# A change to a kernel

A Trainium2 kernel in raw Bass. Each change is traced through the code before it is run; then its result is given, and at the end why.

## The inputs

From the reference program:

~~~python
D_MODEL = 1024
BATCH = 1
SEQ = 512
DEPTH = 1
DEC_BATCH = 8
DEC_SEQ = 8
PAST_LEN = 1024
PAGE_SIZE = 128
N_META = 16
HEAD_DIM = 64
N_HEADS = D_MODEL // 128
N_KV = N_HEADS // 4
Q_PER_KV = N_HEADS // N_KV
WINDOW = 128
ATT_BLOCK = 128
GLA_HEADS = 4
GLA_DK = D_MODEL // 2
GLA_DV = D_MODEL
GLA_HK = GLA_DK // GLA_HEADS
GLA_HV = GLA_DV // GLA_HEADS
GLA_RANK = 16
GLA_TAU = 16.0
GLA_CHUNK = 64
N_GROUPS = 4
EXP_PER_GROUP = 8
N_EXPERTS = N_GROUPS * EXP_PER_GROUP
TOP_K = 2
D_EXPERT = D_MODEL // 4
DN_ALPHA = (2.0 * DEPTH) ** 0.25
DN_BETA = (8.0 * DEPTH) ** -0.25
EPS = 1e-5
IN_WIDTHS = (N_HEADS * HEAD_DIM, N_KV * HEAD_DIM, N_KV * HEAD_DIM, GLA_DK, GLA_DK, GLA_DV, GLA_RANK, GLA_DV, 2 * D_MODEL)
kernel_name = "hybrid_swa_gla_hmoe_decoder_step"
~~~

The reference program's inputs, by name, type and shape:

~~~text
x_prompt: float32 [1, 512, 1024]
x_sample: float32 [8, 8, 1024]
state_swa_k: float32 [1, 8, 128, 2, 64]
state_swa_v: float32 [1, 8, 128, 2, 64]
state_gla: float32 [1, 8, 4, 128, 256]
meta_tokens: float32 [16, 1024]
ln_emb_g: float32 [1024]
ln_emb_b: float32 [1024]
w_in: float32 [1, 1024, 5904]
b_gate: float32 [1, 2048]
attn_sink: float32 [1, 8]
w_alpha2: float32 [1, 16, 512]
b_alpha: float32 [1, 512]
gla_norm_g: float32 [1, 1024]
w_attn_br: float32 [1, 512, 1024]
w_gla_br: float32 [1, 1024, 1024]
w_out: float32 [1, 1024, 1024]
ln1_g: float32 [1, 1024]
ln1_b: float32 [1, 1024]
w_router_group: float32 [1, 1024, 4]
b_router_group: float32 [1, 4]
w_router_expert: float32 [1, 1024, 32]
b_router_expert: float32 [1, 32]
w_exp_gate: float32 [1, 32, 1024, 256]
w_exp_up: float32 [1, 32, 1024, 256]
w_exp_down: float32 [1, 32, 256, 1024]
ln2_g: float32 [1, 1024]
ln2_b: float32 [1, 1024]
~~~

## The kernel

This version passes the check below. Parts that the changes do not touch are left out, as marked.

~~~python
import concourse.bass as bass
from concourse import mybir
from contextlib import ExitStack
P = 128
D = 1024
KC = D // P
SEQ, NB_S, T_S, N_META = 512, 8, 8, 16
NS = NB_S * T_S
TQ = SEQ + NS
T = TQ + N_META
TILES = 5
ROWS = [P, P, P, P, NS]
ROWS_ALL = [P, P, P, P, NS + N_META]
HQ = TQ // 2
HA = T // 2
HEADS, N_KV, HD, WINDOW = 8, 2, 64, 128
GH, HK, HV = 4, 128, 256
CH = 64
NCH = SEQ // CH
RANK = 16
N_EXP, N_GRP, EPG, F = 32, 4, 8, 256
EPS = 1e-5
ALPHA = 2.0 ** 0.25
C_Q, C_K, C_V, C_GQ, C_GK, C_GV, C_GA, C_GR, C_GATE = 0, 512, 640, 768, 1280, 1792, 2816, 2832, 3856
MAX_PAIRS = 25
FIXED = 15
NSLOT = 3
# ... lines 28 to 34 stand in the diff
PLACE = [0, 1, 2, 4, 3, 5]
CONST = {}
_at = 0
for _n, _w in (("ident", 128), ("tri", 128), ("ones", 128), ("scan", T), ("bias", 2048), ("sbias", 272),
               ("cmask", 64), ("smask", 64), ("bmask", 8), ("i4", 4), ("i8", 8), ("i4v", 20), ("inval", 10), ("restart", 160), ("vals", 20), ("pid", 1), ("plow", 1), ("eid", 32), ("e31", 32), ("evens", 9),
               ("iota", 128)):
    CONST[_n] = (_at, _w)
    _at += _w
CONST_W = _at
VEC = {}
_at = 0
for _n, _w in (("sink", 8), ("ssink", 2), ("balpha", 4), ("bgate", 16), ("normg", 8), ("brout", 36), ("embg", 8), ("embb", 8), ("ln1g", 8), ("ln1b", 8)):
    VEC[_n] = (_at, _w)
    _at += _w
VEC_W = _at
UNITS = [("p", j, pair) for j in range(4) for pair in range(4)] + [("s", bg, kv) for bg in range(2) for kv in range(2)]
BETWEEN = [(x, i) for x in (2, 3) for i in range(TILES)]
SU_ORDER = (0, 2, 1, 3)
def beside_states(g):
    return [("gr", t, x) for t in (g - 1, g + 3) for x in range(2)] if g else [("gv", 1, i) for i in range(TILES)]
def job_order():
    o = []
    for i in range(TILES):
        o += [(("hT", i, 0), "A"), (("hT", i, 1), "V")]
        if i == 2:
            o.append((("q", 0, 0), "A"))
    o += [(("q", t, x), "A") for t, x in ((1, 0), (0, 1), (1, 1))]
    o += [(("ga", x), "V") for x in range(2)]
# ... lines 63 to 100 left out
    for i in range(TILES + 1):
        if i < TILES:
            o.append((("mix", 0, i), "V"))
        if i >= 2:
            o.append((("rt", i - 2), "V"))
# ... lines 106 to 109 left out
    o.append((("rt", TILES - 1), "V"))
# ... lines 111 to 118 left out
def layout():
    at = {}
    top = 0
    for n, w in (("const", CONST_W), ("vec", VEC_W), ("lng", D), ("lnb", D), ("wrt", KC * 36), ("small", 256),
                 ("ring", (RING + 2) * SLOT), ("hT", KC * T), ("gq", GH * TQ), ("gk", GH * T), ("gv", TILES * D),
# ... lines 124 to 147 left out
    GU, DN, mid = KC * 512 * 4, 2 * D * 4, at["ring"] + 4 * 4 * SLOT
    for x, n in ((0, 0), (GU, 1), (3 * GU, 2)):
        at[f"wgu{n}"] = mid + x
# ... lines 151 to 156 left out
    at["wgu4"], at["onepair"] = at["osb"], at["osb"] + GU
    assert at["onepair"] + 4 * 10 * 3 * COLS <= at["R"]
# ... lines 159 to 162 left out
    at["XT"] = at["rowhot"] = at["const"] + 4 * CONST["bias"][0]
    assert at["XT"] % 32 == 0 and at["rowhot"] + 4 * 10 * P <= at["const"] + 4 * CONST["cmask"][0]
# ... lines 165 to 168 left out
def decoder_kernel(nc, A, O):
# ... lines 170 to 172 left out
    INDEX = {k: n for n, (k, _) in enumerate(ORDER)}
    DRAINER = dict(ORDER)
    DRAINS = {}
    for eng in "AV":
        for n, k in enumerate([k for k, e in ORDER if e == eng]):
# ... lines 178 to 180 left out
    CHUNKS = [n for n, _ in LAST_USE]
    AT = layout()
    ctx = ExitStack()
    with ctx:
        arena_base = -(-nc.sbuf_base // 32) * 32
        ctx.enter_context(nc.sbuf_tensor("arena", [P, AT["end"] // 4], f32))
        views = []
        def sb(name, shape, dt=f32):
            n = 1
            for x in shape[1:]:
                n *= x
            views.append(name)
            ap = nc.alloc_sbuf_tensor_at(f"{name}_{len(views)}", [P, n], dt, offset=arena_base + AT[name])[:, :]
            if len(shape) == 3:
                ap = ap.rearrange("p (a b) -> p a b", b=shape[2])
            if len(shape) == 4:
                ap = ap.rearrange("p (a b c) -> p a b c", b=shape[2], c=shape[3])
            return ap
        def rounded(name, shape):
            return sb(name, shape, f32r)
        def sem(name):
            return ctx.enter_context(nc.semaphore(name))
        const = sb("const", [P, CONST_W])
        vec = sb("vec", [P, VEC_W])
        def cst(n):
            return const[:, CONST[n][0]:CONST[n][0] + CONST[n][1]]
        def vc(n):
            return vec[:, VEC[n][0]:VEC[n][0] + VEC[n][1]]
        ident, tri, ones = cst("ident"), cst("tri"), cst("ones")
        bias = cst("bias").rearrange("p (h k c) -> p h k c", h=4, k=2)
        sbias = cst("sbias").rearrange("p (k c) -> p k c", k=2)
        lng, lnb = sb("lng", [P, D]), sb("lnb", [P, D])
        wrt = sb("wrt", [P, KC, 36])
        small = sb("small", [P, 256])
        ring = sb("ring", [P, RING + 2, SLOT])
        hx = sb("osb", [P, KC, T])
        ring_r = rounded("ring", [P, RING + 2, SLOT])
        hT_hi, hT_lo = rounded("hT", [P, KC, T]), rounded("osb", [P, KC, T])
        lo_r, lo_ln = rounded("hlo_r", [P, 5, T]), rounded("hlo_ln", [P, 3, T])
        gq, gk = sb("gq", [P, GH, TQ]), sb("gk", [P, GH, T])
        gq_flat = sb("gq", [P, GH * TQ])
        sg = sb("gq", [P, 8, TQ])
        gv = sb("gv", [P, TILES, D])
        yg_hi, yg_lo = rounded("gv", [P, 8, TQ]), rounded("gq", [P, 8, TQ])
        h, osb, mixT = sb("gv", [P, TILES, D]), sb("osb", [P, TILES, D]), sb("osb", [P, 8, TQ])
        h1T = sb("h1T", [P, 8, TQ])
        yaT = sb("yaT", [P, 4, TQ])
        ya_hi, ya_lo = rounded("ya_hi", [P, 4, TQ]), rounded("yaT", [P, 4, TQ])
        qs = sb("qs", [P, NB_S, 4 * T_S])
        qT, kT, v, vm = sb("qT", [P, 4, SEQ]), sb("kT", [P, T]), sb("v", [P, TILES, P]), sb("vm", [P, P])
        vn, ktok = sb("vn", [P, 8, P]), sb("ktok", [P, 2, P])
        gaT = sb("gaT", [P, T])
        dx, dt_, den = sb("dx", [P, 2, T]), sb("dt", [P, 2, T]), sb("den", [P, 2, T])
        S, PT = sb("S", [P, 3, 512]), sb("PT", [P, 3, 4 * P])
        sbk, sbv, kbT = sb("sbk", [P, 8, P]), sb("sbv", [P, 8, P]), sb("kbT", [P, 8, P])
        stat = sb("stat", [P, 3, 16])
        kem, am = sb("kem", [P, 2, 5, P]), sb("am", [P, 2, 4 * P + NS])
        Sp, s0, kes = sb("Sp", [P, 9, 256]), sb("s0", [P, 8, 256]), sb("kes", [P, 8, P])
        qz, junk = sb("qz", [P, 576]), sb("junk", [P, 256])
        sgA, sgB = sb("sgA", [P, 4, HQ]), sb("sgB", [P, 4, HQ])
        h1 = sb("h1", [P, TILES, D])
        fin, em = small[:, 0:68].rearrange("p (g c) -> p g c", c=17), small[:, 68:104].rearrange("p (g c) -> p g c", c=9)
        ss, rr = small[:, 104:124], small[:, 124:144]
        bst = small[:, 144:144 + 60].rearrange("p (i c) -> p i c", c=12)
        mv = small[:, 204:214].rearrange("p (i c) -> p i c", c=2)
        rstd = small[:, 214:224]
        epsc = small[:, 224:226]
        wgu = [[sb(f"wgu{2 * n + a}", [P, 2, KC, F]) for a in range(2)] for n in range(NSLOT)]
# ... lines 249 to 254 stand in the diff
        w2 = ctx.enter_context(nc.sbuf_tensor("w2", [RANK, GH * HK], f32))
        y0, y1, junk2 = sb("y0", [P, TILES, D]), sb("y1", [P, TILES, D]), sb("junk2", [P, D])
        lst = ctx.enter_context(nc.sbuf_tensor("lst", [1, 132], i32))
        idx = ctx.enter_context(nc.sbuf_tensor("idx", [P, 2, 2], i32))
        wsel = ctx.enter_context(nc.sbuf_tensor("wsel", [P, 1], f32))
        rs_off = [0]
        rs_base = sb("rs", [P, 4 * TQ])
        def scratch(n):
            o = rs_off[0]
            rs_off[0] += n
            assert rs_off[0] <= 4 * TQ
            return rs_base[:, o:o + n]
        R = {}
        for n, w in (("lg", 5 * 36), ("gmax", 5), ("gt", 20), ("gmin", 5), ("goh", 20), ("eg", 20), ("gsum", 5),
                     ("pr", 160), ("ein", 40), ("m1", 5), ("t8", 40), ("mn", 5), ("oh1", 40), ("oh2", 40), ("m2", 5),
                     ("ex", 5), ("w1", 5), ("M12", 320), ("M", 160), ("cnt", 32), ("nt", 32), ("inc", 32), ("C", 160), ("V", 160),
                     ("t320", 320), ("e10", 10), ("p10", 10), ("slot", 10), ("pair", 10), ("val", 30),
                     ("hot", 10 * COLS), ("eg1", 1), ("t9", 9), ("n9", 1)):
            R[n] = scratch(w)
        psum = [ctx.enter_context(nc.psum_tensor(f"bank{n}", [P, 512], f32)) for n in range(NBANK)]
        last_bank = psum[NBANK - 1]
        def bank(key):
            return psum[INDEX[key] % NBANK]
        h_d = nc.dram_tensor("h_spill", [TILES * P, D], f32, kind="Internal").ap()
        h1_d = nc.dram_tensor("h1_rows", [TQ, D], f32, kind="Internal").ap()
        y_d = nc.dram_tensor("expert_rows", [2 * TQ, D], f32, kind="Internal").ap()
        w2_in = sem("w2_in")
        h_scaled = sem("h_scaled")
# ... lines 283 to 320 left out
        rows_moved = sem("rows_moved")
        max_ready = sem("max_ready")
        p_exp = sem("p_exp")
        p_norm = sem("p_norm")
        s0_in = sem("s0_in")
        s0_out = sem("s0_out")
        sp_out = sem("sp_out")
        kes_ready = sem("kes_ready")
        ss_ready = sem("ss_ready")
        rms_ready = sem("rms_ready")
        sp_final = sem("sp_final")
        s0_final = sem("s0_final")
        y_norm = sem("y_norm")
        h1_ready = sem("h1_ready")
        h1_stored = sem("h1_stored")
        rt_exp_in = sem("rt_exp_in")
        rt_exp = sem("rt_exp")
        mask_ready = sem("mask_ready")
        h1_normal = sem("h1_normal")
        pool_held = sem("pool_held")
        hot_ready = sem("hot_ready")
        tb_ready = sem("tb_ready")
        ids_ready = sem("ids_ready")
        list_ready = sem("list_ready")
        wg_in = [sem(f"wg_in{n}") for n in range(NSLOT)]
        wd_in = [sem(f"wd_in{n}") for n in range(NSLOT)]
        gu_full = [sem(f"gu_full{n}") for n in range(NSLOT)]
        dn_full = [sem(f"dn_full{n}") for n in range(NSLOT)]
# ... lines 349 to 354 stand in the diff
        silu_done, act_done, at_done = sem("silu_done"), sem("act_done"), sem("at_done")
        w_ready = sem("w_ready")
        y_rows = sem("y_rows")
        y_back = [sem(f"y_back{i}") for i in range(TILES)]
        y_out = sem("y_out")
        out_done = sem("out_done")
        y_ready = sem("y_ready")
        loop_done = sem("loop_done")
        OUTS = [0]
        block = ctx.enter_context(nc.Block())
        def wait_job(eng, key):
            eng.wait_ge(act_drained if DRAINER[key] == "A" else dve_drained, DRAINS[key])
        def wait_inputs(eng):
            for i in range(TILES):
                eng.wait_ge(x_in[i], 32 if i == TILES - 1 else 16)
        def wait_full(eng, key):
            eng.wait_ge(psum_full, INDEX[key] + 1)
        def chunk_parts(n):
            slot = ring[:, PLACE[CHUNKS.index(n) % RING], :]
            w_in = A["w_in"][0].rearrange("(k p) n -> p k n", p=P)
            place = slot.rearrange("p (k n) -> p k n", n=256)
            y = int(n[-1]) if n[-1].isdigit() else 0
            x = 256 * y
            if n[0] == "q":
                return place, [(place, A["w_q"].rearrange("(k p) n -> p k n", p=P)[:, :, x:x + 256])]
            if n == "ga":
                place = slot[:, 0:KC * RANK].rearrange("p (k n) -> p k n", n=RANK)
# ... lines 382 to 395 left out
        def flat(n):
            w = KC * RANK if n == "ga" else 4 * 256 if n[:3] == "brA" else SLOT
            c, high = PLACE[CHUNKS.index(n) % RING], PLACE[RING + CHUNKS.index(n) % 2]
            return ring[:, c, 0:w], ring_r[:, c, 0:w], ring_r[:, high, 0:w]
        def parts(n):
            w = RANK if n == "ga" else 256
            _, low, high = flat(n)
# ... lines 403 to 406 left out
        def use(g, n):
            return (g % n, g // n) if isinstance(g, int) else (FIXED % n, g + (FIXED // n - FIXED))
        def x_place(g):
            return (g % NX, g // NX) if isinstance(g, int) else (FIXED % NX, g + (FIXED // NX - FIXED))
        def y_place(g):
            return (g % NY, g // NY) if isinstance(g, int) else (FIXED % NY, g + (FIXED // NY - FIXED))
        def wait_y_free(eng, g):
            n, k = y_place(g)
            if not isinstance(g, int) or k:
                eng.wait_ge(y_sent[n], k * 16)
        def wo(x, kc):
            return wo_places[x][kc // 4][:, kc % 4 * 512:kc % 4 * 512 + 512]
        def wait_chunk(eng, n):
            c = CHUNKS.index(n)
            total = sum(len(chunk_parts(m)[1]) for k, m in enumerate(CHUNKS[:c + 1]) if k % RING == c % RING)
            eng.wait_ge(wchunk[c % RING], 16 * total)
        @block.sync
        def _(sp):
            def wo_half_in(x):
                w = A["w_out"][0].rearrange("(k p) n -> p k n", p=P)[:, :, 512 * x:512 * x + 512]
                for i in range(2):
                    sp.dma_start(wo_places[x][i].rearrange("p (k n) -> p k n", n=512), w[:, 4 * i:4 * i + 4, :])\
                      .then_inc(wo_in[x], 16)
            sp.dma_start(const[:, 0:384], A["const"][:, 0:384]).then_inc(const_in, 16)
            sp.dma_start(vec, A["vec"]).then_inc(const_in, 16)
            for c, n in enumerate(CHUNKS):
                if c == 0:
                    sp.wait_ge(x_in[2], 16)
                if c == 2:
                    wait_inputs(sp)
                if c >= RING:
                    wait_full(sp, LAST_USE[c - RING][1])
                for place, src in chunk_parts(n)[1]:
                    sp.dma_start(place, src).then_inc(wchunk[c % RING], 16)
                if n == "q1":
                    sp.dma_start(const[:, 384:CONST_W], A["const"][:, 384:CONST_W]).then_inc(tables_in, 16)
            wait_full(sp, ("gB", 7, 1))
            wo_half_in(0)
            wait_full(sp, ("bA", 7, 1))
            wo_half_in(1)
            def gate_up_in(e, n, a):
                for half, w in enumerate(("w_exp_gate", "w_exp_up")):
                    sp.dma_start(wgu[n][a][:, half], A[w][0][e, :, :].rearrange("e (p k) f -> p (e k) f", p=P))\
                      .then_inc(wg_in[n], 16)
            def down_in(e, n, a):
                sp.dma_start(wd[n][a][:, :, :], A["w_exp_down"][0][e, :, :].rearrange("e (p k) n -> p (e k) n", p=P))\
                  .then_inc(wd_in[n], 16)
            def expert(g, a):
                return slice(2 * g + a, 2 * g + a + 1)
            wait_full(sp, ("bB", 7, 1))
            sp.wait_ge(h_back, 16 * TILES)
            for a in range(2):
                gate_up_in(expert(0, a), 0, a)
            for a in range(2):
                down_in(expert(0, a), 0, a)
            gate_up_in(expert(1, 0), 1, 0)
            down_in(expert(1, 0), 1, 0)
            wait_full(sp, ("mix", 1, TILES - 1))
            gate_up_in(expert(1, 1), 1, 1)
            down_in(expert(1, 1), 1, 1)
            gate_up_in(expert(2, 0), 2, 0)
            down_in(expert(2, 0), 2, 0)
# ... lines 469 to 474 stand in the diff
                for a in range(2):
                    gate_up_in(experts[a], n, a)
            def pair_down_in(g, experts):
                n, k = use(g, NSLOT)
# ... lines 479 to 486 stand in the diff
            sp.wait_ge(list_ready, 1)
            pairs = sp.value_load(lst[0:1, 128:129], min_val=FIXED + 1, max_val=MAX_PAIRS)
            with sp.Fori(FIXED, pairs) as g:
                both = [bass.ds(sp.value_load(lst[0:1, bass.ds(g * 2 + a, 1)], min_val=0, max_val=N_EXP - 1), 1)
                        for a in range(2)]
                pair_gate_up_in(g, both)
                pair_down_in(g, both)
            sp.wait_ge(loop_done, 1)
            for i in range(TILES):
                r = ROWS[i]
                sp.dma_start(y0[0:r, i, :], y_d[i * P:i * P + r, :]).then_inc(y_back[i], 16)
                sp.dma_start(y1[0:r, i, :], y_d[TQ + i * P:TQ + i * P + r, :]).then_inc(y_back[i], 16)
            for i in range(TILES):
                sp.wait_ge(y_ready, i + 1)
                dst = O[0][0, i * P:i * P + P, :] if i < 4 else O[1].rearrange("b t d -> (b t) d")
                sp.dma_start(dst, y0[0:ROWS[i], i, :]).then_inc(y_out, 16)
            sp.wait_ge(y_out, 16 * TILES)
        @block.gpsimd
        def _(pool):
            wait_inputs(pool)
            pool.dma_start(w2[:, :], A["w_alpha2"][0]).then_inc(w2_in, 16)
            pool.dma_start(lng, A["ln_emb_g"].partition_broadcast(P)).then_inc(ln_in, 16)
            pool.dma_start(lnb, A["ln_emb_b"].partition_broadcast(P)).then_inc(ln_in, 16)
            for i in range(TILES):
                cols = slice(i * P, i * P + ROWS_ALL[i])
                pool.wait_ge(h_hi2, i + 1)
                pool.tensor_tensor(hT_lo[:, 4:8, cols], hx[:, 4:8, cols], hT_hi[:, 4:8, cols], ALU.subtract)\
# ... lines 514 to 564 left out
            def hold(g):
                if not isinstance(g, int):
                    pool.sem_inc(pool_held, 1)
            def gather(g, rows):
                n, _ = x_place(g)
# ... lines 570 to 572 left out
            def send(g, rows):
                n, _ = y_place(g)
# ... lines 575 to 604 left out
        def _(act):
            chain = [0]
            def link(ins):
                chain[0] += 1
                ins.then_inc(act_chain, 1)
                act.wait_ge(act_chain, chain[0])
# ... lines 611 to 637 left out
            def high(n):
# ... lines 639 to 642 left out
                src, _, dst = flat(n)
                act.activation(dst, src, ACT.Copy).then_inc(w_hi, 1)
            def turned(i):
                r = ROWS_ALL[i]
                cols = slice(i * P, i * P + r)
# ... lines 648 to 800 left out
            for i in range(TILES):
                cols = slice(i * P, i * P + ROWS[i])
# ... lines 803 to 844 left out
            def silu(g):
                n, k = use(g, NSLOT)
                act.wait_ge(gu_full[n], k + 1)
                if not isinstance(g, int) or g:
# ... lines 849 to 877 left out
        def _(dve):
            chain = [0]
            def link(ins):
                chain[0] += 1
                ins.then_inc(dve_chain, 1)
                dve.wait_ge(dve_chain, chain[0])
# ... lines 884 to 888 left out
            def normalise(n, buf, i, r):
                dve.wait_ge(ln_std, (i + 2) // 2 if n == 0 else 3 + i + 1)
                link(dve.reciprocal(rstd[0:r, i:i + 1], rstd[0:r, 5 + i:6 + i]))
                return dve.tensor_scalar(buf[0:r, i, :], buf[0:r, i, :], mv[0:r, i, 0:1], rstd[0:r, i:i + 1],
                                         ALU.subtract, ALU.mult)
# ... lines 894 to 914 left out
            def low(n):
                dve.wait_ge(w_hi, CHUNKS.index(n) + 1)
                src, dst, high = flat(n)
                dve.tensor_tensor(dst, src, high, ALU.subtract).then_inc(w_split, 1)
            def turned(i):
                r = ROWS_ALL[i]
                wait_full(dve, ("hT", i, 1))
                cols = slice(i * P, i * P + r)
# ... lines 923 to 927 left out
                dve.tensor_tensor(hT_lo[:, 0:4, cols], hx[:, 0:4, cols], hT_hi[:, 0:4, cols], ALU.subtract)\
# ... lines 929 to 943 left out
            def decay(g):
                b = g % 2
                dve.wait_ge(log_ready, g + 1)
                link(dve.scalar_tensor_tensor(dx[:, b, :], dx[:, b, :], 0.0, dt_[:, b, :], ALU.min, ALU.subtract))
                link(dve.tensor_tensor_scan(dt_[:, b, :], cst("scan"), dx[:, b, :], 0.0, ALU.mult, ALU.add))
                bp = dt_[:, b, 0:SEQ].rearrange("p (c t) -> p c t", t=CH)
                dve.tensor_tensor(dx[:, b, 0:SEQ].rearrange("p (c t) -> p c t", t=CH), bp,
                                  bp[:, :, 31:32].broadcast_to([P, NCH, CH]), ALU.subtract)
                dve.tensor_tensor(dx[:, b, TQ:T], dt_[:, b, TQ:T], dt_[:, b, TQ + 7:TQ + 8].broadcast_to([P, N_META]),
                                  ALU.subtract)
# ... lines 954 to 1005 left out
            for u in range(n + 3):
                if u < n:
# ... lines 1008 to 1025 left out
                    dve.tensor_tensor(st[:, 4:4 + m], sink, st[:, 0:m], ALU.subtract)
# ... lines 1027 to 1050 left out
                if 0 <= w < n:
                    kind, a, b = UNITS[w]
                    kv = b // 2 if kind == "p" else b
                    rows = slice(HD * kv, HD * kv + HD)
# ... lines 1055 to 1070 left out
            for g in range(GH):
# ... lines 1072 to 1075 left out
                dve.tensor_tensor(kes[0:NS, :, :], kem[0:NS, b, 4:5, :].broadcast_to([NS, 8, P]),
                                  cst("bmask")[0:NS, :].rearrange("p (b c) -> p b c", c=1).broadcast_to([NS, 8, P]),
# ... lines 1078 to 1084 left out
                for x in range(2):
                    half = slice(64 * x, 64 * x + 64)
                    dve.tensor_tensor(av[half, :, half], bk[half, 0:4, :],
                                      cst("cmask")[half, :].rearrange("p (a t) -> p a t", a=1).broadcast_to([64, 4, 64]),
                                      ALU.mult)
                dve.tensor_tensor(am[0:NS, b, 4 * P:4 * P + NS], bk[0:NS, 4, :], cst("smask")[0:NS, :], ALU.mult)\
# ... lines 1091 to 1144 left out
            for i in range(TILES):
                cols = slice(i * P, i * P + ROWS[i])
                dve.wait_ge(yg_high, i + 1)
                dve.tensor_tensor(yg_lo[:, :, cols], sg[:, :, cols], yg_hi[:, :, cols], ALU.subtract).then_inc(yg_split, 1)
            dve.wait_ge(ya_high, 1)
            dve.tensor_tensor(ya_lo, yaT, ya_hi, ALU.subtract).then_inc(ya_split, 1)
# ... lines 1151 to 1173 left out
            dve.tensor_copy(R["val"][:, 0:20], cst("vals"))
# ... lines 1175 to 1177 left out
            def logits(i):
                r = ROWS[i]
                key = ("rt", i)
# ... lines 1181 to 1210 left out
            wait_job(dve, ("rt", 4))
# ... lines 1212 to 1215 left out
            def tab(n, b):
                return cst(n).rearrange("p (i b) -> p i b", i=1).broadcast_to([P, TILES, b])
# ... lines 1218 to 1223 left out
            first_max(lg[:, :, 0:4], 4, "gmax", "gt", "gmin", "goh", "i4",
                      cst("i4v").rearrange("p (i b) -> p i b", b=4))
            link(dve.tensor_tensor(v3("eg", 4), lg[:, :, 0:4], bc("gmax", 4), ALU.subtract))
# ... lines 1227 to 1236 left out
            dve.tensor_tensor(R["ex"], R["m2"], R["m1"], ALU.subtract).then_inc(rt_exp_in, 1)
# ... lines 1238 to 1244 left out
            dve.tensor_tensor_scan(R["C"], cst("restart"), R["M"], 0.0, ALU.mult, ALU.add).then_inc(mask_ready, 1)
            def chosen(out):
                return dve.tensor_reduce(R[out], R["t320"].rearrange("p (c e) -> p c e", e=32), AX.X, ALU.add)
            link(dve.tensor_tensor(R["t320"].rearrange("p (c e) -> p c e", e=32),
                                   R["M12"].rearrange("p (c e) -> p c e", e=32),
                                   cst("eid").rearrange("p (c e) -> p c e", c=1).broadcast_to([P, 10, 32]), ALU.mult))
            link(chosen("e10"))
            link(dve.tensor_tensor(R["e10"], R["e10"], cst("inval"), ALU.add))
            key = ("cnt",)
            wait_full(dve, key)
            dve.tensor_scalar(R["cnt"], bank(key)[:, 0:32], 1.0, 32.5, ALU.max, ALU.subtract).then_inc(dve_drained, 1)
            wait_job(dve, key)
            link(dve.tensor_scalar(R["nt"], R["cnt"], 1.0 / 64, ROUND, ALU.mult, ALU.add))
            link(dve.tensor_scalar(R["nt"], R["nt"], ROUND, None, ALU.subtract))
            link(dve.tensor_tensor_scan(R["inc"], ones[:, 0:32], R["nt"], 0.0, ALU.mult, ALU.add))
            link(dve.tensor_tensor(R["nt"], R["inc"], R["nt"], ALU.subtract))
            link(dve.scalar_tensor_tensor(R["nt"], R["nt"], 64.0, cst("e31"), ALU.mult, ALU.add))
            key = ("pos",)
            wait_full(dve, key)
            pos = bank(key)[:, 0:160].rearrange("p (e i) -> p i e", i=TILES)
            link(dve.scalar_tensor_tensor(v3("V", 32), pos, 63.5, R["nt"].rearrange("p (i e) -> p i e", i=1)
                                          .broadcast_to([P, TILES, 32]), ALU.is_gt, ALU.mult))
            dve.tensor_tensor(v3("V", 32), v3("V", 32), pos, ALU.add).then_inc(dve_drained, 1)
            wait_job(dve, key)
            link(dve.tensor_tensor(R["t320"].rearrange("p (n c) -> p n c", n=2), R["M12"].rearrange("p (n c) -> p n c", n=2),
                                   R["V"].rearrange("p (n c) -> p n c", n=1).broadcast_to([P, 2, 160]), ALU.mult))
            link(chosen("p10"))
            link(dve.tensor_tensor(R["slot"], R["p10"], R["e10"], ALU.add))
            link(dve.tensor_scalar(R["pair"], R["slot"], 63.5, 1.0 / P, ALU.subtract, ALU.mult))
            link(dve.tensor_scalar(R["pair"], R["pair"], ROUND, ROUND, ALU.add, ALU.subtract))
            link(dve.scalar_tensor_tensor(R["p10"], R["pair"], -float(P), R["slot"], ALU.mult, ALU.add))
            def ten(ap, n):
                return ap.rearrange("p (c n) -> p c n", n=1).broadcast_to([P, ap.shape[1], n])
            hot = R["hot"].rearrange("p (c n) -> p c n", n=COLS)
# ... lines 1279 to 1289 stand in the diff
            link(dve.tensor_reduce(R["gsum"], v3("eg", 4), AX.X, ALU.add))
            link(dve.tensor_scalar(R["w1"], R["ex"], 1.0, None, ALU.add))
            link(dve.tensor_tensor(R["w1"], R["w1"], R["gsum"], ALU.mult))
            link(dve.reciprocal(R["val"][:, 20:25], R["w1"]))
            link(dve.tensor_tensor(R["val"][:, 25:30], R["val"][:, 20:25], R["ex"], ALU.mult))
            pair_values(2).then_inc(hot_ready, 1)
            link(dve.tensor_scalar(R["cnt"], R["inc"], cst("pid"), None, ALU.is_le))
            link(dve.tensor_reduce(R["eg1"], R["cnt"], AX.X, ALU.add))
            dve.tensor_scalar(R["eg1"], R["eg1"], cst("plow"), float(N_EXP - 1), ALU.add, ALU.min).then_inc(ids_ready, 1)
            key = ("tbl",)
            wait_full(dve, key)
            dve.tensor_scalar(tbi[:, :, :].rearrange("p c g -> p (c g)"), bank(key)[:, 0:2 * COLS], float(PAD_ROW), None, ALU.add)\
               .then_inc(tb_ready, 1)
            dve.wait_ge(tb_ready, 1)
            dve.sem_inc(dve_drained, 1)
            link(dve.tensor_scalar(R["t9"], cst("evens"), R["inc"][:, 31:32], None, ALU.is_lt))
            link(dve.tensor_reduce(R["n9"], R["t9"], AX.X, ALU.add))
            link(dve.tensor_scalar(lst[0:1, 128:129], R["n9"][0:1, 0:1], float(FIXED + 1), None, ALU.add))
            key = ("tbw",)
            wait_full(dve, key)
            dve.tensor_copy(tbw[:, :], last_bank[:, 0:COLS])
            dve.tensor_copy(lst[0:1, 0:128], last_bank[0:1, P:2 * P]).then_inc(dve_drained, 1)
            wait_job(dve, key)
            dve.sem_inc(list_ready, 1)
            def drain_xt(g):
                dve.wait_ge(xt_full, g + 1)
                dve.tensor_copy(XT[:, 4:8, :], psum[1][:, :].rearrange("p (k c) -> p k c", k=4)).then_inc(xt_dve, 1)
            def gate(g):
                dve.wait_ge(silu_done, g + 1)
                if not isinstance(g, int) or g:
                    dve.wait_ge(at_full, g)
                dve.tensor_tensor(act_, psum[2 + use(g, 2)[0]][:, F:2 * F], sil, ALU.mult).then_inc(act_done, 1)
            def scaled(g, weight):
                n, k = use(g, NSLOT)
                xv, yv = Xg[:, x_place(g)[0], :], Yt[:, y_place(g)[0], :]
                dve.wait_ge(x_scaled, g + 1)
                wait_y_free(dve, g)
                dve.wait_ge(dn_half, g + 1)
                dve.scalar_tensor_tensor(yv[:, 0:512], psum[5][:, :], weight, xv[:, 0:512], ALU.mult, ALU.add)
                dve.wait_ge(dn_full[n], k + 1)
                dve.scalar_tensor_tensor(yv[:, 512:D], psum[6][:, :], weight, xv[:, 512:D], ALU.mult, ALU.add)\
                   .then_inc(y_rows, 1)
            drain_xt(0)
            gate(0)
# ... lines 1334 to 1367 left out
        def _(pe):
# ... lines 1369 to 1381 left out
            def feature_job(key, w, cols, lo, n):
                bk = open_bank(key)
                m = cols.stop - cols.start
                for kc in range(KC):
                    ins = split_product(bk[0:m, 0:n], (w[0][:, kc, cols], w[1][:, kc, cols]),
                                        (hT_hi[:, kc, lo:lo + n], phase["lo"](kc)[:, lo:lo + n]), kc == 0, kc == KC - 1)
                full(ins)
            def token_job(key, w, cols, i):
                bk = open_bank(key)
                r = ROWS_ALL[i]
                t = slice(i * P, i * P + r)
                for kc in range(KC):
                    ins = split_product(bk[0:r, 0:cols.stop - cols.start], (hT_hi[:, kc, t], phase["lo"](kc)[:, t]),
                                        (w[0][:, kc, cols], w[1][:, kc, cols]), kc == 0, kc == KC - 1)
                full(ins)
            pe.wait_ge(const_in, 16 * 2)
            def turn(i):
                r = ROWS_ALL[i]
                pe.wait_ge(xn_ready, i + 1)
                for x in range(2):
                    bk = open_bank(("hT", i, x))
                    for k in range(4):
                        c = (4 * x + k) * P
                        ins = pe.transpose(bk[:, k * P:k * P + r], h[0:r, i, c:c + P], ident[0:r, 0:r])
                    full(ins)
            def query_job(t, x):
                feature_job(("q", t, x), parts(f"q{t // 2}"), slice(t % 2 * P, t % 2 * P + P), x * HQ, HQ)
# ... lines 1409 to 1427 left out
            for x in range(2):
                feature_job(("ga", x), parts("ga"), slice(0, RANK), x * HA, HA)
# ... lines 1430 to 1441 left out
            for x in range(2):
                feature_job(("k", x), w, slice(0, P), x * HA, HA)
            for i in range(TILES):
                token_job(("v", i), w, slice(P, 2 * P), i)
            for n, wd_ in (("gq", HQ), ("gk", HA)):
                for g in range(GH):
# ... lines 1448 to 1450 left out
                    for x in range(2):
                        feature_job((n, g, x), w, slice(g % 2 * P, g % 2 * P + P), x * wd_, wd_)
            def gla_values(x, tiles):
                wait_split(pe, f"gv{x}")
                for i in tiles:
                    token_job(("gv", x, i), parts(f"gv{x}"), slice(0, 256), i)
            gla_values(0, range(TILES))
            wait_job(pe, ("k", 1))
            full(pe.transpose(open_bank(("ktok", 0))[:, 0:P], kT[:, 384:512], ident[:, :]))
            full(pe.transpose(open_bank(("ktok", 1))[0:NS, 0:P], kT[:, SEQ:TQ], ident[:, :]))
            pe.wait_ge(state_in, 32)
            for x in range(2):
                bk = open_bank(("kbT", x))
                for b in range(4):
                    ins = pe.transpose(bk[:, b * P:b * P + P], sbk[:, 4 * x + b, :], ident[:, :])
                full(ins)
            def scores(u):
                kind, a, b = UNITS[u]
                bk = open_bank(("s", u))
                if kind == "p":
                    rows = slice(HD * (b // 2), HD * (b // 2) + HD)
# ... lines 1472 to 1487 left out
            def turn(u):
# ... lines 1489 to 1491 left out
                if kind == "p":
                    for kv in range(2):
                        c = kv * 256
                        if a:
                            pe.transpose(bk[:, c:c + P], S[:, u % 3, c:c + P], ident[:, :])
                        else:
                            pe.transpose(bk[0:N_META, c:c + P], S[:, u % 3, c + P - N_META:c + P], ident[:, :])
                        ins = pe.transpose(bk[:, c + P:c + 256], S[:, u % 3, c + P:c + 256], ident[:, :])
                else:
                    pe.transpose(bk[:, 0:P], S[:, u % 3, 0:P], ident[:, :])
                    ins = pe.transpose(bk[0:T_S, P:2 * P], S[:, u % 3, P:P + T_S], ident[:, :])
                full(ins)
            def values(u):
# ... lines 1505 to 1509 left out
                cols = slice(HD * kv, HD * kv + HD)
# ... lines 1511 to 1541 left out
            def output_gate(t, x):
                pe.wait_ge(lo_moved, 1)
                wait_split(pe, f"gr{t % 4}")
                feature_job(("gr", t, x), parts(f"gr{t % 4}"), slice(t // 4 * P, t // 4 * P + P), x * HQ, HQ)
            for g in range(GH):
# ... lines 1547 to 1549 left out
                for i in range(4):
                    ins = pe.transpose(bk[:, i * P:i * P + P], gk[:, g, i * P:i * P + P], ident[:, :])
                full(ins)
                full(pe.transpose(open_bank(("keT", g, 1))[0:NS + N_META, 0:P], gk[:, g, SEQ:T], ident[:, :]))
# ... lines 1554 to 1560 left out
                gcol = slice(g * HV, g * HV + HV)
                for c in range(-1, NCH):
# ... lines 1563 to 1572 left out
                    if n >= 0:
                        _, t, x = beside_states(g)[n]
# ... lines 1575 to 1613 left out
            for i in range(TILES):
                r = ROWS[i]
                pe.wait_ge(y_norm, i + 1)
                for x in range(2):
                    bk = open_bank(("yT", i, x))
                    for k in range(4):
                        c = (4 * x + k) * P
                        ins = pe.transpose(bk[:, k * P:k * P + r], osb[0:r, i, c:c + P], ident[0:r, 0:r])
                    full(ins)
            for y in range(4):
                blocks = [(m, x, slice(m % 2 * P, m % 2 * P + P)) for m in (2 * y, 2 * y + 1) for x in range(2)]
# ... lines 1625 to 1628 left out
                for n, (high, low), nk in (("A", (ya_hi, ya_lo), 4), ("B", (yg_hi, yg_lo), 8)):
# ... lines 1630 to 1635 left out
                    for m, x, cols in blocks:
                        bk = open_bank(("b" + n, m, x))
                        t = slice(x * HQ, x * HQ + HQ)
                        for kc in range(nk):
                            ins = split_product(bk[:, 0:HQ], (wh[:, kc, cols], wl[:, kc, cols]),
                                                (high[:, kc, t], low[:, kc, t]), kc == 0, kc == nk - 1)
# ... lines 1642 to 1644 left out
            def mix_job(x, i):
# ... lines 1646 to 1649 left out
                for kc in range(KC):
                    ins = pe.matmul(bk[0:r, :], mixT[:, kc, i * P:i * P + r], wo(x, kc), start=(kc == 0),
                                    stop=(kc == KC - 1))
                full(ins)
            def router_job(i):
                wait_job(pe, ("h1T", i, 0))
                wait_job(pe, ("h1T", i, 1))
                bk = open_bank(("rt", i))
                r = ROWS[i]
                for kc in range(KC):
                    ins = pe.matmul(bk[0:r, 0:36], h1T[:, kc, i * P:i * P + r], wrt[:, kc, :], start=(kc == 0),
                                    stop=(kc == KC - 1))
                full(ins)
            for i in range(TILES + 1):
                if i < TILES:
                    mix_job(0, i)
                if i >= 2:
                    router_job(i - 2)
                if i < TILES:
                    mix_job(1, i)
                if i:
                    j = i - 1
                    r = ROWS[j]
                    if j < TILES - 1:
                        pe.wait_ge(h1_ready, j + 1)
                    else:
                        pe.wait_ge(h1_normal, 1)
                    for x in range(2):
                        bk = open_bank(("h1T", j, x))
                        for k in range(4):
# ... lines 1680 to 1696 stand in the diff
            wait_job(pe, ("pos",))
            for c in range(10):
                pe.matmul(last_bank[:, 0:COLS], rowhot[:, c, :], onepair[:, c, 2], start=(c == 0), stop=(c == 9))
# ... lines 1700 to 1705 stand in the diff
                if not isinstance(g, int) or g:
                    pe.wait_ge(xt_act, g)
                    pe.wait_ge(xt_dve, g)
                for k in range(KC):
                    ins = pe.transpose(psum[k // 4][:, k % 4 * P:k % 4 * P + P], Xg[:, m, k:D:KC], ident)
                ins.then_inc(xt_full, 1)
            def gate_up(g):
                n, k = use(g, NSLOT)
# ... lines 1714 to 1725 stand in the diff
                for k in range(2):
                    ins = pe.transpose(psum[4][:, k * P:k * P + P], act_[:, k:F:2], ident)
                ins.then_inc(at_full, 1)
            def down(g):
                n, k = use(g, NSLOT)
                pe.wait_ge(at_done, g + 1)
                pe.wait_ge(wd_in[n], k * 32 + 32)
                if not isinstance(g, int) or g:
                    pe.wait_ge(y_rows, g)
                for half in range(2):
                    for kc in range(2):
                        for a in range(2):
                            t = slice(64 * a, 64 * a + 64)
                            ins = pe.matmul(psum[5 + half][t, :], aT[:, kc, t], wd[n][a][:, kc, 512 * half:512 * half + 512],
                                            start=(kc == 0), stop=(kc == 1))
                    if half == 0:
                        ins.then_inc(dn_half, 1)
                ins.then_inc(dn_full[n], 1)
            turn_x(0)
            gate_up(0)
            turn_x(1)
            for g in range(FIXED):
                if g + 1 < FIXED:
                    gate_up(g + 1)
                turn_a(g)
                if g + 2 <= FIXED:
                    turn_x(g + 2)
# ... lines 1753 to 1760 left out
def constants():
# ... lines 1762 to 1767 left out
    put("ident", np.eye(P))
# ... lines 1769 to 1799 left out
    put("vals", np.concatenate([tok, tok, tok, tok + TQ], axis=1) - float(PAD_ROW))
    put("iota", np.tile(np.arange(P), (P, 1)))
# ... lines 1802 to 1807 left out
_INS = ["x_prompt", "x_sample", "state_swa_k", "state_swa_v", "state_gla", "meta_tokens", "ln_emb_g", "ln_emb_b", "w_in",
        "w_alpha2", "w_attn_br", "w_gla_br", "w_out", "ln1_g", "ln1_b", "w_router_group", "w_router_expert", "w_exp_gate",
        "w_exp_up", "w_exp_down", "ln2_g", "ln2_b"]
_OUTS = [(1, SEQ, D), (NB_S, T_S, D), (1, 1, WINDOW, N_KV, HD), (1, 1, WINDOW, N_KV, HD), (1, 1, GH, HK, HV),
         (1, NB_S, WINDOW, N_KV, HD), (1, NB_S, WINDOW, N_KV, HD), (1, NB_S, GH, HK, HV)]
def kernel(**inputs):
# ... lines 1814 to 1838 left out
    A = {n: nc.dram_tensor(f"in_{n}", a.shape, _mybir.dt.from_np(a.dtype), kind="ExternalInput").ap()
         for n, a in arrays.items()}
    O = [nc.dram_tensor(f"out_{i}", shape, _mybir.dt.float32, kind="ExternalOutput").ap()
         for i, shape in enumerate(_OUTS)]
# ... lines 1843 to 1845 left out
~~~

## The check

Each version is built for the chip and then run in the instruction-level simulator with its race detector on. The run must end, and the outputs must be finite and agree with the reference within bounds. A version can fail by a data race, a semaphore race, a deadlock, NaN or inf, wrong values, a read of memory that it has not written, or a refusal by the build. The simulator fills memory that was never written with NaN and refuses most reads of bytes that still belong to an earlier tile.

## Change 1, to the kernel above

~~~diff
--- before.py
+++ after.py
@@ -28,7 +28,7 @@
 COLS = MAX_PAIRS + 1
 NX, NY = 4, 1
 ROUND = 12582912.0
-PAD_ROW = 4096
+PAD_ROW = 1024
 NBANK = 8
 RING = 4
 SLOT = KC * 256
@@ -249,6 +249,7 @@
         wd = [[sb(f"wd{2 * n + a}", [P, 2, D]) for a in range(2)] for n in range(NSLOT)]
         Xg, XT, Yt = sb("Xg", [P, NX, D]), sb("XT", [P, KC, P]), sb("Yt", [P, NY, D])
         sil, act_, aT = sb("sil", [P, F]), sb("act", [P, F]), sb("aT", [P, 2, P])
+        rowhot_r, onepair_r = rounded("rowhot", [P, 10, P]), rounded("onepair", [P, 10, 3, COLS])
         rowhot, onepair = sb("rowhot", [P, 10, P]), sb("onepair", [P, 10, 3, COLS])
         tbi = ctx.enter_context(nc.sbuf_tensor("tbi", [P, 2, COLS], i32))
         tbw = ctx.enter_context(nc.sbuf_tensor("tbw", [P, COLS], f32))
@@ -349,6 +350,7 @@
         gathered = [sem(f"gathered{n}") for n in range(NX)]
         y_sent = [sem(f"y_sent{n}") for n in range(NY)]
         idx_ready = sem("idx_ready")
+        gu_half = sem("gu_half")
         x_scaled, dn_half = sem("x_scaled"), sem("dn_half")
         xt_full, at_full = sem("xt_full"), sem("at_full")
         xt_act, xt_dve = sem("xt_act"), sem("xt_dve")
@@ -469,6 +471,10 @@
             wait_full(sp, ("rt", TILES - 1))
             gate_up_in(expert(2, 1), 2, 1)
             down_in(expert(2, 1), 2, 1)
+            def gate_up_part_in(e, n, a, k):
+                for half, w in enumerate(("w_exp_gate", "w_exp_up")):
+                    sp.dma_start(wgu[n][a][:, half, k], A[w][0][e, :, :].rearrange("e (p k) f -> p (e k) f", p=P)[:, k])\
+                      .then_inc(wg_in[n], 16)
             def pair_gate_up_in(g, experts):
                 n, k = use(g, NSLOT)
                 sp.wait_ge(gu_full[n], k)
@@ -479,8 +485,13 @@
                 sp.wait_ge(dn_full[n], k)
                 for a in range(2):
                     down_in(experts[a], n, a)
+            for half in range(2):
+                sp.wait_ge(gu_full[0] if half else gu_half, 1)
+                for a in range(2):
+                    gate_up_part_in(expert(NSLOT, a), 0, a, slice(KC // 2 * half, KC // 2 * half + KC // 2))
             for g in range(NSLOT, FIXED):
-                pair_gate_up_in(g, [expert(g, a) for a in range(2)])
+                if g > NSLOT:
+                    pair_gate_up_in(g, [expert(g, a) for a in range(2)])
                 if g > NSLOT:
                     pair_down_in(g - 1, [expert(g - 1, a) for a in range(2)])
             pair_down_in(FIXED - 1, [expert(FIXED - 1, a) for a in range(2)])
@@ -1279,11 +1290,11 @@
             link(dve.tensor_tensor(hot, cst("iota")[:, 0:COLS].rearrange("p (c n) -> p c n", c=1)
                                    .broadcast_to([P, 10, COLS]), ten(R["pair"], COLS), ALU.is_equal))
             def pair_values(n):
-                return dve.tensor_tensor(onepair[:, :, n, :], hot, ten(R["val"][:, 10 * n:10 * n + 10], COLS), ALU.mult)
+                return dve.tensor_tensor((onepair if n == 2 else onepair_r)[:, :, n, :], hot, ten(R["val"][:, 10 * n:10 * n + 10], COLS), ALU.mult)
             for n in range(2):
                 pair_values(n).then_inc(hot_ready, 1)
             for n in range(2):
-                dve.tensor_tensor(rowhot[:, 5 * n:5 * n + 5, :], cst("iota").rearrange("p (c n) -> p c n", c=1)
+                dve.tensor_tensor(rowhot_r[:, 5 * n:5 * n + 5, :], cst("iota").rearrange("p (c n) -> p c n", c=1)
                                   .broadcast_to([P, 5, P]), ten(R["p10"][:, 5 * n:5 * n + 5], P), ALU.is_equal)\
                    .then_inc(hot_ready, 1)
             dve.wait_ge(rt_exp, 1)
@@ -1680,17 +1691,23 @@
                             c = (4 * x + k) * P
                             ins = pe.transpose(bk[:, k * P:k * P + r], h1[0:r, j, c:c + P], ident[0:r, 0:r])
                         full(ins)
+            def run_on(n):
+                wait_job(pe, ("rt", TILES - 2))
+                for _ in range(n):
+                    pe.matmul(bank(("rt", TILES - 2))[:, 0:P], ident, ident, start=True, stop=True)
             router_job(TILES - 1)
+            run_on(24)
             pe.wait_ge(mask_ready, 1)
             by_expert = R["C"].rearrange("p (e i) -> p e i", i=TILES)
             full(pe.matmul(open_bank(("cnt",))[:, 0:32], ones, by_expert[:, :, TILES - 1], start=True, stop=True))
             bk = open_bank(("pos",))
             pe.matmul(bk[:, 0:160], tri, R["M"], start=True, stop=False)
             full(pe.matmul(bk[:, 0:160], ones, R["C"], start=False, stop=True))
+            run_on(16)
             bk = open_bank(("tbl",))
             for c in range(10):
                 pe.wait_ge(hot_ready, 3 if c < 5 else 4)
-                ins = pe.matmul(bk[:, 0:2 * COLS], rowhot[:, c, :], onepair[:, c, 0:2].rearrange("p n g -> p (n g)"),
+                ins = pe.matmul(bk[:, 0:2 * COLS], rowhot_r[:, c, :], onepair_r[:, c, 0:2].rearrange("p n g -> p (n g)"),
                                 start=(c == 0), stop=(c == 9))
             full(ins)
             pe.wait_ge(hot_ready, 5)
@@ -1700,6 +1717,7 @@
             pe.wait_ge(ids_ready, 1)
             full(pe.matmul(last_bank[0:1, P:2 * P], R["eg1"], ident, start=True, stop=True))
             wait_job(pe, ("tbl",))
+            run_on(12)
             def turn_x(g):
                 m, k = x_place(g)
                 pe.wait_ge(gathered[m], k * 16 + 16)
@@ -1714,12 +1732,14 @@
                 bk = psum[2 + use(g, 2)[0]]
                 pe.wait_ge(xt_act, g + 1)
                 pe.wait_ge(xt_dve, g + 1)
-                pe.wait_ge(wg_in[n], k * 64 + 64)
+                pe.wait_ge(wg_in[n], k * 64 + 64 + (0 if n or (isinstance(g, int) and g == 0) else 64))
                 for kc in range(KC):
                     for a in range(2):
                         t = slice(64 * a, 64 * a + 64)
                         ins = pe.matmul(bk[t, :].rearrange("p (h f) -> p h f", h=2), XT[:, kc, t], wgu[n][a][:, :, kc, :],
                                         start=(kc == 0), stop=(kc == KC - 1))
+                    if isinstance(g, int) and g == 0 and kc == KC // 2 - 1:
+                        ins.then_inc(gu_half, 1)
                 ins.then_inc(gu_full[n], 1)
             def turn_a(g):
                 pe.wait_ge(act_done, g + 1)
~~~

### Trace

1. The hunks in order.
- `PAD_ROW` goes from 4096 to 1024. It enters the table `vals` and the add that produces `tbi`.
- `rowhot_r` and `onepair_r` are new f32r views at the addresses of `rowhot` and `onepair`.
- `gu_half` is a new semaphore.
- `gate_up_part_in` is new. It loads part of `wgu[n][a]` and increments `wg_in[n]`.
- The load for pair 3 is split into two k halves, and the loop skips the gate/up load at g = 3.
- The DVE writes of `onepair` planes 0 and 1 and of `rowhot` go through the f32r views.
- `run_on` adds 24, 16 and 12 PE matmuls into the bank of `("rt", 3)`.
- The `tbl` matmul reads the f32r views.
- The `wg_in` threshold gains 64 for slot 0 except at g = 0, and the g = 0 matmul at kc = 3 increments `gu_half`.

2. `PAD_ROW`, the arithmetic. `put("vals", np.concatenate([tok, tok, tok, tok + TQ], axis=1) - float(PAD_ROW))` gives 20 columns. `pair_values(0)` takes columns 0:10 (tok, tok). `pair_values(1)` takes columns 10:20 (tok, tok + TQ). The `tbl` matmul sums one-hot times value over the ten columns, and `dve.tensor_scalar(tbi..., float(PAD_ROW), None, ALU.add)` adds the constant back. A filled slot therefore yields its row: 0 to 575 in plane 0, 0 to 1151 in plane 1. An empty slot has sum 0 and yields `PAD_ROW` exactly, in both planes.

3. Are there empty slots? There are 576 tokens with two choices, so 1152 assignments. `alu.max` with 1.0 on `cnt` and the rounding by 64 give each expert at least one block of 64 slots, and two blocks make a pair. The 15 fixed pairs alone, plus at least one from `FIXED + 1`, hold 16 × 128 = 2048 slots. At least 896 slots are empty, whatever the routing.

4. Is index 1024 outside both DRAM tables? `h1_d` is `[TQ, D]`, 576 rows, so 1024 is outside it, as 4096 was. `y_d` is `[2 * TQ, D]`, 1152 rows with last row 1151. Index 4096 was outside and 1024 is inside. The bodies of `gather` and `send` are left out, so the bound written there cannot be read. It can be bracketed: `sp.dma_start(y1[0:r, i, :], y_d[TQ + i * P:TQ + i * P + r, :])` reads up to 1087 + 64 = row 1151, and the second choice of token 575 has plane-1 value 575 + 576 = 1151. Any row bound on the send that admits 1151 admits 1024.

5. What is row 1024? It is 576 + 448, the second-choice row of token 448. Every empty slot now sends its `Yt` row there. `scaled` computes `psum * weight + xv`. An empty slot has a zero sum in `tbw`, so its row is `xv`: whatever `Xg` holds in a row whose gather was dropped, not token 448's expert result. The genuine row is written once.

6. Can the genuine write still be the last? The sends run in pair order: `wait_y_free` with `NY = 1` makes DVE wait for `y_sent[0]` of the previous send before it rewrites `Yt`. Pads occur in many pairs, most likely including some after the pair that holds the genuine row. For the genuine row to survive it must be sent after the last pair that has pads, or be in that pair and win inside that DMA. The Trainium skill's DMA page warns that destination indices must be unique within one scatter, and that with a repeated row one writer's data stays. So row 1024 almost surely ends holding pad data. Then `y_back[3]` brings it into `y1` at tile 3 (448 = 3 × 128 + 64), and the last normalisation of token 448 uses it.

7. Which class? Successive sends are ordered through `y_sent`, so no unordered pair of sends follows from the printed lines. Is the pad data NaN? Those `Xg` rows already went through `turn_x` as input to a transpose of `Xg[:, m, k:D:KC]`. The version before the change has the same empty slots, with an index outside `h1_d` too, and it passes the check, so NaN in a pad row is unlikely. They are therefore likely finite, and so is the error in token 448.

8. Rounded operands. Both `tbl` operands are written by DVE under f32r views before `hot_ready` reaches 3 and 4, and PE waits for those values. The one-hots are 0 and 1. Valid table values lie between -1024 and 127, needing no more than 11 significant bits, against 12 before. The skill does not give f32r precision. Plane 2 stays f32 at both write and read. No legality question is left open by a printed line.

9. `gu_half` and the split load. At g = 0 the matmul at kc = 3, a = 1 increments it. The TensorE page states that matmuls complete in program order, so k 0 to 3 of both a tiles has been read when SP writes `slice(0, 4)`. The second half waits for `gu_full[0] >= 1`. Both are closed.

10. Counts on `wg_in[0]`. Pair 0 adds 64. The split pair 3 has 2 halves × 2 experts × 2 matrices = 8 DMAs, 128, total 192. The threshold at g = 3 (k = 1) is 64 + 64 + 64 = 192. At g = 6 it is 256, with 192 + 64 issued. At g = 12 (k = 4) it is 384, matching 192 + 3 × 64. At dynamic g = 15 `use` gives slot 0, k = 5: 448, matching 384 + 64. Slots 1 and 2 are unchanged. `pair_down_in(3)` still runs at g = 4.

11. `run_on`. Its first line waits for the drain of `("rt", 3)`, so that bank's reader has finished. The order by the PE loop is rt3, h1T(4,0), h1T(4,1), rt4, cnt, pos, tbl, seven consecutive keys, so the bank differs from those of the six jobs that follow rt3. Could it be `last_bank`, which holds `tbw` while DVE copies it and the last 12 matmuls run? The full ORDER is left out. `tbw` as the eighth key would take bank b + 7, not b, if it uses its own numbered bank. This collision is not shown. If the bank is one of psum[0] to psum[6], PE order covers the later expert writes.

12. Weighing. The split load, thresholds and rounded operands close on their lines. The fault met on every routing is the pad destination: row 1024 lies inside the 1152 rows of `y_d`, and at least 896 empty slots aim at it. The run should end with finite outputs and a wrong output row for prompt token 448. Wrong values are the forecast. A race report or a bound hidden in `send` is the residual doubt.

Verdict before the run: it gives wrong values (chance of passing: 9 in 100).

### Result

The version read memory that it had not written, or went out of bounds.

~~~text
RuntimeError: Attempt to read data for sbuf tensor rowhot_75_123 (id: 81) accessed memory that's potentially conflicting with
  - rowhot_73_121 (line 193, 
~~~

## Trying a fix

The cut message refuses a read through `rowhot_75_123`, id 81, over bytes of `rowhot_73_121`, whose "line 193" likely is its allocation. `sb` numbers views in call order: 73 is `rowhot_r`, 75 is f32 `rowhot`. DVE now writes the one-hots only through `rowhot_r`; `tbl` reads that view, but the `tbw` matmul still reads `rowhot`. The changed DVE write set it off. `tbw` needs unrounded weights, so after `tbl` is full DVE must rewrite the one-hots through `rowhot`, and PE must wait for seven `hot_ready` increments. Rounding `tbw` instead could round its weights. `onepair` plane 2 keeps one view. Steps 4 to 6 also found pad row 1024 inside `y_d`; 2048 lies outside, and table magnitudes 897 to 2048 fit 11 significant bits.

~~~diff
--- before.py
+++ after.py
@@ -29,5 +29,5 @@
 NX, NY = 4, 1
 ROUND = 12582912.0
-PAD_ROW = 1024
+PAD_ROW = 2048
 NBANK = 8
 RING = 4
@@ -1314,4 +1314,8 @@
             dve.wait_ge(tb_ready, 1)
             dve.sem_inc(dve_drained, 1)
+            for n in range(2):
+                dve.tensor_tensor(rowhot[:, 5 * n:5 * n + 5, :], cst("iota").rearrange("p (c n) -> p c n", c=1)
+                                  .broadcast_to([P, 5, P]), ten(R["p10"][:, 5 * n:5 * n + 5], P), ALU.is_equal)\
+                   .then_inc(hot_ready, 1)
             link(dve.tensor_scalar(R["t9"], cst("evens"), R["inc"][:, 31:32], None, ALU.is_lt))
             link(dve.tensor_reduce(R["n9"], R["t9"], AX.X, ALU.add))
@@ -1711,5 +1715,5 @@
                                 start=(c == 0), stop=(c == 9))
             full(ins)
-            pe.wait_ge(hot_ready, 5)
+            pe.wait_ge(hot_ready, 7)
             wait_job(pe, ("pos",))
             for c in range(10):
~~~

The rewrite follows `wait_full` on `tbl`, so every rounded read is over, and PE's wait for 7 covers all increments: 2 planes, 2 one-hot halves, plane 2, 2 rewrites. `XT` shares these bytes but is written only after PE's later `turn_x(0)`. No space is added, and DVE needs nothing from `tbw` before the rewrite, so no cycle forms. Remaining risks are f32r precision at 11 bits, a left-out use of `PAD_ROW`, and the bank that `run_on` writes. Chance of passing: 84 in 100.

The patched version passed the check.

The run confirms the patched lines together; none was tested alone, so neither 2048 nor the fault at 1024 is proven, and no chip run was made. The rewrite stores the same 0s and 1s in the same bytes, so for the one-hots it only quiets the check. It costs two DVE writes, and the weight matmuls can no longer start before DVE has passed `wait_full` on `tbl`. "`tbw` needs unrounded weights" is not shown by a printed line: the change merely kept them f32. That `XT` is written only later rests partly on left-out ACT lines.

## Why change 1 failed

The check treats every call of `sb` as a separate tensor, even at one address, and most reads are refused when their bytes were last written under another name, as this matmul's read of `rowhot` was. The check's description and the message supply that rule. Before the change, the one f32 view `rowhot` served the DVE writes and both groups of matmuls.

The pad row has its own rule, not shown by a run of its own. An empty slot's index must not name a row that a filled slot writes. `y_d` has 1152 rows, so 1024 is a genuine row, while 2048 and the old 4096 are not. The bound in `send` is left out, so what it drops is likely, not read.

A chip would likely take no harm from the refused read (not run). The address is the same, the values are 0 and 1, and `hot_ready` orders the write before it.

The trace in hindsight. Step 8 went wrong. It says "Both `tbl` operands are written by DVE under f32r views" and "Plane 2 stays f32 at both write and read", then closes. It followed `onepair` plane 2 into the weight matmul but not that matmul's other operand, `rowhot[:, c, :]`. Listing each reader of `rowhot` against the name of its writer would have shown the mismatch. Its sentence "No legality question is left open by a printed line" was false.

Steps 3 and 4 hold by the printed numbers on the rows of `y_d` and the empty slots. Steps 5 and 6 infer the damage, since the body of `send` is left out. The failing run stopped before any output was compared, and the patched version moved the pad row to 2048 in the same try, so the forecast of wrong values was never run alone. Step 12 ranked it first only because step 8 had closed.

To carry over. When a change adds a second typed view over the same SBUF bytes and moves the writes to it, list every reader of the old name, both operands of each matmul included, and check that each reads under the name that wrote the bytes.
